# Turning on the seven-product (Winograd-style) block multiply for one group of chunks, with its weight differences and dependency lists rebuilt as scheduled jobs

A Trainium2 kernel in Tile, reviewed for correctness before it was run.

## The reference

~~~python
import numpy as np
def setup_inputs():
    B, S, D = (16, 2048, 1024)
    return {'x': np.random.randn(B, S, D).astype(np.float32), 'w': np.random.randn(D, D).astype(np.float32), 'decay': (0.9 * np.random.rand(D) + 0.05).astype(np.float32)}
def reference(x, w, decay):
    B, S, D = x.shape
    xw = x @ w
    out = np.zeros_like(xw)
    out[:, 0, :] = xw[:, 0, :].copy()
    for t in range(1, S):
        out[:, t, :] = decay[None, :] * out[:, t - 1, :] + xw[:, t, :]
    return out.astype(np.float32)
import numpy as _np_drawn
_drawn = setup_inputs
def setup_inputs():
    _np_drawn.random.seed(47498954)
    return _drawn()
~~~

## The kernel before

This version passed the check below.

~~~python
import dataclasses
import heapq
from contextlib import ExitStack
import concourse.bass as bass
import concourse.tile as tile
from concourse import mybir
from concourse._compat import with_exitstack
from concourse.masks import make_identity
FP32 = mybir.dt.float32
BF16 = mybir.dt.bfloat16
ALU = mybir.AluOpType
def _ap(ap_obj: bass.AP, new_ap, extra_offset=0):
    return dataclasses.replace(
        ap_obj,
        ap=[list(p) for p in new_ap],
        offset=ap_obj.offset + extra_offset,
    )
@with_exitstack
def kernel_body(
    ctx: ExitStack,
    tc: tile.TileContext,
    x: bass.AP,
    w: bass.AP,
    decay: bass.AP,
    out: bass.AP,
):
    nc = tc.nc
    pin = tc.keep_in_program_order
    B, S, D = x.shape
    assert w.shape == (D, D)
    NQ = 4
    P = 32
    CQ = D // NQ
    K = CQ // P
    M = K // 2
    TL = 512
    NJ = TL // P
    NC = S // TL
    R = K // 2
    CH = D // 2
    CR = CH // NQ
    OTS, XTS, SOS, HS = 3, 4, 7, 4
    FROM, TO = 34, 244
    merged = ()
    const = ctx.enter_context(tc.tile_pool(name="const", bufs=1))
    sb = ctx.enter_context(tc.tile_pool(name="sb", bufs=1))
    psp = ctx.enter_context(tc.tile_pool(name="psp", bufs=1, space=bass.MemoryType.PSUM))
    turns = {}
    def ring(pool, name, count, shape, dtype=FP32):
        i = turns[name] = turns.get(name, -1) + 1
        return pool.tile(shape, dtype, name=f"{name}{i % count}")
    def quad(q):
        return slice(q * P, (q + 1) * P)
    chunks = [(b, c * TL) for b in range(B) for c in range(NC)]
    nch = len(chunks)
    groups = [[c, c + 1] for c in range(0, nch, 2)]
    for g in groups:
        assert chunks[g[0]][0] == chunks[g[1]][0]
    dec = const.tile([128, K], FP32, name="dec")
    squares = [const.tile([128, K], FP32, name="squares")]
    wsb = const.tile([128, K, K, NQ, P], BF16, name="wsb")
    wcols = wsb.rearrange("p k (h r) q i -> p k h q r i", h=2)
    def ot_tile(nj):
        return ring(sb, "ot", OTS, [128, nj, CR])
    xb_of = {}
    xw_of = {}
    xt_of = {}
    def load(c, q, j0=0, j1=NJ):
        b, t0 = chunks[c]
        if c not in xb_of:
            xb_of[c] = ring(sb, "xb", 3, [128, NJ, CQ], BF16)
        pin(nc.gpsimd.dma_start(
            out=xb_of[c][quad(q), j0:j1],
            in_=_ap(x, [[D, P], [P * D, j1 - j0], [1, CQ]],
                    (b * S + t0 + j0 * P) * D + q * CQ)))
    def turn(c, j0=0, j1=NJ, m0=0, m1=M):
        if c not in xw_of:
            xw_of[c] = ring(sb, "xw", 2, [128, M, NJ, P, 2], BF16)
        src = xb_of[c][:, j0:j1].rearrange("p j c -> p (j c)").bitcast(FP32)
        dst = xw_of[c].rearrange("p m j i e -> p (m j i e)").bitcast(FP32)
        pin(nc.vector.transpose(
            out=dst.rearrange("p (m j i) -> p j m i", m=M, i=P)[:, j0:j1, m0:m1],
            in_=src.rearrange("p (j m c) -> p j m c", m=M, c=P)[:, :, m0:m1]))
    def part(c, copy, m0, m1, j0=0, j1=NJ):
        if c not in xt_of:
            xt_of[c] = ring(sb, "xt", XTS, [128, M, 2, TL], BF16)
        src = xw_of[c][:, m0:m1, j0:j1].rearrange("p m j i e -> p m e (j i)")
        pin(copy(out=xt_of[c][:, m0:m1, :, j0 * P:j1 * P], in_=src))
    def matmul(ps, n, k, xt, t0=0, t1=TL, start=0, pairs=None):
        if pairs is None:
            rhs = xt[:, k // 2, k % 2, t0:t1]
        else:
            rhs = pairs[:, k // 2, t0 // P:t1 // P, :, k % 2].rearrange("p j i -> p (j i)")
        lhs = wsb[:, k, n].rearrange("p q i -> p (q i)")
        pin(nc.tensor.matmul(
            out=ps[:, t0:t1] if ps.shape[1] >= t1 else ps,
            lhsT=lhs,
            rhs=rhs,
            start=(k == 0 and t0 == start),
            stop=(k == K - 1),
        ))
    last = {}
    class Tile:
        def __init__(self, g, n, ps, outlets):
            self.b, self.t0 = chunks[g[0]]
            self.T = TL * len(g)
            self.n, self.ps, self.outlets = n, ps, outlets
            self.paired = n % R != R - 1
            if len(tiles) in flips or len(tiles) - len(slots) in flips:
                self.paired = not self.paired
            self.turn = len(tiles)
            self.before = None if self.t0 == 0 else last[n]
            self.kept = self.t0 + self.T < S
            last[n] = self
        @property
        def so(self):
            if not hasattr(self, "held"):
                self.held = sb.tile([128, 2 * TL + 2], FP32, name=f"so{self.turn % SOS}")
            return self.held
        @property
        def prev(self):
            return None if self.before is None else self.before.keep
        @property
        def line(self):
            return self.so[:, 2:self.T + 2]
        def decayed(self, src, spot=None):
            if spot is None:
                h = ring(sb, "h", HS, [128, TL])
            else:
                h = sb.tile([128, TL], FP32, name=f"h{spot}")
            h = h[:, 0:self.T // 2]
            pin(nc.scalar.activation(
                out=h, in_=src, func=mybir.ActivationFunctionType.Copy,
                scale=dec[:, self.n:self.n + 1]))
            return h
        def pair(self):
            if self.paired:
                self.copy()
                self.odd()
                self.zero()
                self.join()
        def copy(self):
            pin(nc.scalar.copy(out=self.line, in_=self.ps))
        def odd(self, spot=None):
            src = self.line if self.ps is None else self.ps
            self.g = self.decayed(src[:, 0:self.T:2], spot)
        def zero(self):
            if self.before is None:
                pin(nc.gpsimd.memset(self.so[:, 1:2], 0.0))
            else:
                pin(nc.scalar.copy(out=self.so[:, 1:2], in_=self.prev))
        def join(self):
            odds = self.line[:, 1:self.T:2]
            pin(nc.gpsimd.tensor_tensor(out=odds, in0=self.g, in1=odds, op=ALU.add))
        def scan(self):
            T, n, so = self.T, self.n, self.so
            if self.paired:
                pin(nc.vector.tensor_tensor_scan(
                    out=so[:, 3:T + 2:2],
                    data0=squares[-1][:, n:n + 1].to_broadcast([128, T // 2]),
                    data1=so[:, 3:T + 2:2],
                    initial=0.0 if self.before is None else self.prev,
                    op0=ALU.mult,
                    op1=ALU.add,
                ))
            else:
                parts = self.ps if isinstance(self.ps, tuple) else (self.ps,)
                size = T // len(parts)
                for i, ps in enumerate(parts):
                    self.run(ps, i * size, size)
        def run(self, ps, t, size):
            n, so = self.n, self.so
            if t:
                before = so[:, t + 1:t + 2]
            else:
                before = 0.0 if self.before is None else self.prev
            pin(nc.vector.tensor_tensor_scan(
                out=so[:, t + 2:t + 2 + size],
                data0=dec[:, n:n + 1].to_broadcast([128, size]),
                data1=ps,
                initial=before,
                op0=ALU.mult,
                op1=ALU.add,
            ))
        def scan_half(self, half):
            size = self.T // 2
            self.run(self.ps[half], half * size, size)
        def complete(self):
            if self.paired:
                self.even()
                self.fill()
            if self.kept:
                self.save()
        def even(self, spot=None):
            self.h = self.decayed(self.so[:, 1:self.T + 1:2], spot)
        def fill(self):
            evens = self.line[:, 0:self.T:2]
            pin(nc.gpsimd.tensor_tensor(out=evens, in0=self.h, in1=evens, op=ALU.add))
        def save(self):
            self.keep = const.tile([128, 1], FP32, name=f"keep{self.n}", bufs=2)
            pin(nc.scalar.copy(out=self.keep, in_=self.so[:, self.T + 1:self.T + 2]))
        def back(self, half=None):
            n, c0 = self.n, self.n % R * P
            for outlet in self.outlets:
                if half not in (None, outlet.half):
                    continue
                t0, nj = outlet.t0, outlet.nj
                pin(nc.vector.transpose(
                    out=outlet.ot[:, :, c0:c0 + P],
                    in_=self.so[:, 2 + t0:2 + t0 + nj * P].rearrange(
                        "p (i t) -> p i t", t=P)))
                outlet.missing.remove(n)
                if not outlet.missing:
                    outlet.store(self.b, self.t0)
    class Outlet:
        def __init__(self, ns, nj, half=0, queues=(nc.sync,), pieces=1):
            self.pieces = pieces
            self.ns, self.missing, self.half = ns, set(ns), half
            self.nj, self.t0, self.queues = nj, half * nj * P, queues
        @property
        def ot(self):
            if not hasattr(self, "held"):
                self.held = ot_tile(self.nj)
            return self.held
        def store(self, b, t0):
            n0 = self.ns[0]
            c0 = n0 % R * P
            size = len(self.ns) * P
            nj = self.nj // self.pieces
            for j in range(0, self.nj, nj):
                for i, q in enumerate((0, 2, 1, 3)):
                    pin(self.queues[i % len(self.queues)].dma_start(
                        out=_ap(out, [[D, P], [P * D, nj], [1, size]],
                                (b * S + t0 + self.t0 + j * P) * D
                                + n0 // R * CH + q * CR + c0),
                        in_=self.ot[quad(q), j:j + nj, c0:c0 + size]))
    room = [ot_tile(2 * NJ).rearrange("p j c -> p (j c)") for _ in range(2)]
    size = M * CH
    stage = {(0, 0): room[0][:, 0:size],
             (0, 1): room[0][:, size:size * 3 // 2].bitcast(BF16),
             (1, 0): room[1][:, 0:size // 2].bitcast(BF16),
             (1, 1): room[1][:, size // 2:size].bitcast(BF16)}
    def load_w(queues, h, e):
        for i, q in enumerate((0, 2, 1, 3)):
            pin(queues[i % len(queues)].dma_start(
                out=stage[h, e][quad(q)].rearrange("p (m d) -> p m d", m=M),
                in_=_ap(w, [[2 * D, P], [2 * P * D, M], [1, CH]],
                        (q * CQ + e) * D + h * CH)))
    def settle(h, e, m, copy):
        src = stage[h, e][:, m * CH:(m + 1) * CH]
        pin(copy(out=wcols[:, 2 * m + e, h],
                 in_=src.rearrange("p (q r i) -> p q r i", q=NQ, r=R)))
    idle = const.tile([128, TL], BF16, name="idle")
    spare = ring(psp, "spare", 1, [128, TL])
    rows = const.tile([128, 2, P], FP32, name="rows")
    touch = const.tile([128, 1], BF16, name="touch")
    load_w((nc.sync, nc.scalar), 0, 0)
    pin(nc.vector.memset(idle, 0.0))
    pin(nc.vector.memset(rows, 0.0))
    pin(nc.scalar.copy(out=touch, in_=idle[:, 0:1]))
    gates = [const.tile([128, 128], BF16, name=f"gate{q}") for q in range(NQ)]
    for gate in gates:
        pin(nc.vector.memset(gate, 0.0))
    def spin(count, by):
        for _ in range(count):
            pin(nc.tensor.matmul(out=spare, lhsT=by, rhs=idle, start=True, stop=True))
    spin(22, idle[:, 0:128])
    H = NJ // 2
    halves = ((0, H), (H, NJ))
    for q in range(NQ):
        pin(nc.sync.dma_start(
            out=rows[q * P:q * P + R],
            in_=_ap(decay, [[P, R], [CH, 2], [1, P]], q * CR)))
    cols = const.tile([128, 2, P], FP32, name="cols")
    def load_half(i):
        for q in range(NQ):
            load(i // 2, q, *halves[i % 2])
    def spin_on(q):
        pin(nc.scalar.copy(out=gates[q][quad(q), 0:1], in_=xb_of[0][quad(q), 0, 0:1]))
        spin(3 if q < NQ - 1 else 2, gates[q])
    def load_part(i):
        load_w((nc.gpsimd,), *((0, 1), (1, 0), (1, 1))[i])
    def part_one(i, copy):
        part(i // 8, copy, i % 4, i % 4 + 1, *halves[i // 4 % 2])
    def settle_one(i, copy):
        settle(i // 8, i // 4 % 2, i % 4, copy)
    def decays(i):
        pin(nc.vector.transpose(out=cols, in_=rows))
        pin(nc.vector.tensor_copy(
            out=dec.rearrange("p (h r) -> p h r", h=2), in_=cols[:, :, 0:R]))
        square(0)
    def square(i):
        pin(nc.vector.tensor_tensor(
            out=squares[-1][:, 0:K], in0=dec, in1=dec, op=ALU.mult))
    def square_again(i):
        squares.append(ring(psp, "spare1", 1, [128, TL]))
        pin(nc.scalar.copy(out=squares[1][:, 0:K], in_=squares[0]))
    ident = const.tile([128, 128], FP32, name="ident")
    def identity(i):
        pin(nc.gpsimd.memset(ident, 0.0))
        pin(nc.gpsimd.affine_select(
            out=ident, in_=ident, compare_op=ALU.not_equal, fill=1.0, base=0,
            pattern=[[-1, 128]], channel_multiplier=1))
    def ending(i):
        b, t0 = chunks[-1]
        nb = TL // 128
        pts = [ring(psp, name, count, [128, R, 128])
               for name, count in (("spare1", 1), ("ps", 3), ("ps", 3), ("spare", 1))]
        wides = [ring(sb, *spot, [128, NQ, R, P])
                 for spot in (("xb", 3), ("xb", 3), ("xb", 3), ("h", 4))]
        def cross(blocks, rs):
            for i in blocks:
                for r in rs:
                    t = 2 + i * 128
                    pin(nc.tensor.transpose(
                        out=pts[i][:, r], in_=tiles[r - R].so[:, t:t + 128], identity=ident))
        def leave(i, copy):
            pin(copy(out=wides[i].rearrange("p q r i -> p r q i"),
                     in_=pts[i].rearrange("p r (q i) -> p r q i", q=NQ)))
            pin(nc.sync.dma_start(
                out=_ap(out, [[D, 128], [1, CH]], (b * S + t0 + i * 128) * D + CH),
                in_=wides[i].rearrange("p q r i -> p (q r i)")))
        cross((0,), range(R))
        cross((1,), range(R))
        cross((2, 3), range(R - 1))
        cross((2, 3), (R - 1,))
        for i in range(nb):
            leave(i, (nc.scalar.copy, nc.vector.tensor_copy)[i % 2])
    slots = [(g, n) for g in groups[:-1] for n in range(K)]
    slots += [([c], n) for c in groups[-1] for n in range(K)]
    tiles = []
    def turn_and_load(c):
        turn(c)
        if 2 <= c < nch - 3:
            loads.extend((c + 3, q) for q in range(NQ))
    loads = [(c, q) for c in (2, 3, 4) for q in range(NQ)]
    deeds = {
        "P": lambda s: tiles[s % len(slots)].pair(),
        "S": lambda s: tiles[s % len(slots)].scan(),
        "C": lambda s: tiles[s % len(slots)].complete(),
        "B": lambda s: tiles[s % len(slots)].back(),
        "T": turn_and_load,
        "X": lambda c: part(c, nc.scalar.copy, 0, 2),
        "Y": lambda c: part(c, nc.scalar.copy, 2, M),
        "x": lambda c: part(c, nc.vector.tensor_copy, 0, 2),
        "y": lambda c: part(c, nc.vector.tensor_copy, 2, M),
        "W": lambda i: settle_one(i, nc.vector.tensor_copy),
        "w": lambda i: settle_one(i, nc.scalar.copy),
        "M": load_half,
        "U": load_part,
        "E": lambda i: turn(i // 8, *halves[i // 4 % 2], i % 4, i % 4 + 1),
        "F": lambda i: part_one(i, nc.vector.tensor_copy),
        "G": lambda i: part_one(i, nc.scalar.copy),
        "K": spin_on,
        "D": decays,
        "d": square_again,
        "I": identity,
        "V": ending,
        "p": lambda s: tiles[s % len(slots)].copy(),
        "g": lambda s: tiles[s % len(slots)].odd(),
        "z": lambda s: tiles[s % len(slots)].zero(),
        "j": lambda s: tiles[s % len(slots)].join(),
        "a": lambda s: tiles[s % len(slots)].scan_half(0),
        "b": lambda s: tiles[s % len(slots)].scan_half(1),
        "h": lambda s: tiles[s % len(slots)].even(),
        "c": lambda s: tiles[s % len(slots)].fill(),
        "k": lambda s: tiles[s % len(slots)].save(),
        "L": lambda i: load(*loads.pop(0)) if loads else None,
    }
    agenda = {
        -99: "M0 M1 U0 M2 M3 U1 U2 w0 W1 w2 W3 K0 K1 K2 K3 E0 E1 G0 E2 G1 E3 F2 G3 E4 E5 G4 E6 G5 E7 F6 G7 W4 w5 W6 W7 D E8 E9 G8 E10 G9 E11 F10 G11 E12 L E13 G12 L E14 G13 E15 L F14 G15",
        0: "p0 z0 W8 W9 W10 W11",
        1: "g0",
        2: "L S1 L",
        3: "p2 z2 L g2 j0 S3 w12 w13 L w14 L w15 k1",
        4: "j2 B1 d k3",
        5: "p4 L S0 L g4 S2 L k0 h0 j4 B3 h2",
        6: "k2 c0 T2 c2 p5 g5 B0 L X2 L",
        7: "B2 L L Y2 T3 L z4 z5 j5 p6 S4 z6 L g6 L X3 S5 j6 S7 Y3 L S6 h4 k7 k5 c4 k4 h5 B7",
        8: "",
        9: "k6 h6 c5 B4",
        10: "p8 g8 c6 T4 z8 p9 j8 g9 B5 X4",
        11: "L j9 B6 p10 S8 L z9 z10 g10 S9 h8",
        12: "j10 Y4 S11 L c8 h9 T5 c9",
        13: "p12 L g12 B9 j12 X5 S10 L",
        14: "Y5 B8 L B11 h10 z12 c10 S13",
        15: "p14 L g14 S12 j14 T6 h12 L",
        16: "p15 c12 g15 B10 L X6 j15 B12",
        17: "z14 Y6 S14 L B13 z15 h14 S15 p16 z16 c14",
        18: "g16 T7 L h15 j16 p17 g17 B14 z17 c15 X7",
        19: "S16 j17 p18 B15 L g18 L S17 k16 h16 z18 j18",
        20: "Y7 S19 L c16 k17 h17 T8 k19 L c17",
        21: "p20 g20 L S18 j20 B17 B19",
        22: "L h18 p21 c18 B16 k18 g21 B18 z20 L j21 S20",
        23: "p22 z21 z22 S21 L h20 g22 T9 c20 h21",
        24: "X8 k21 k20 j22 S23 Y8 L c21 B20 L",
        25: "B23 k23 p24 B21 g24 z24 j24 S22 X9 z25",
        26: "p25 T10 k22 h22 g25 c22 Y9 S24 j25",
        27: "B22 p26 S25 g26 z26 j26",
        28: "S27 h25 h24 c25 S26 c24",
        29: "B27 h26 c26 T11 p28 g28 j28 B24",
        30: "p29 B25 g29 z28 j29 S28 z29 S29",
        31: "h28 p30 c28 B26 g30 h29 B28 j30 z30",
        32: "c29 S31 S30 h30 B29 c30 p32 g32 z32 j32 B30 B31 L L",
        33: "p33 g33 z33 j33 S32 h32 c32 k32 L L",
        -20: "z-20",
        -19: "p-20 g-20",
        -18: "j-20 S-19 S-20 k-19 B-19",
        -17: "h-20 k-20 c-20 S-18 k-18",
        -16: "I S-17 B-20 p-16 g-16 j-16",
        -15: "z-15 k-17 B-18 z-16",
        -14: "p-15 g-15 z-14 j-15 B-17",
        -13: "p-14 S-16 g-14 j-14 S-15 h-16 k-16 c-16",
        -12: "S-13 h-15 k-15 c-15 S-14 k-13",
        -11: "p-12 B-13 h-14 B-15 g-12 c-14 k-14 B-16",
        -10: "j-12 B-14 z-12 S-12 z-10 S-11",
        -9: "p-10 k-12 g-10 h-12 B-11 j-10 k-11",
        -8: "S-9 c-12 S-10 k-9",
        -7: "z-7 B-12 h-10 k-10 B-9 c-10 S-8",
        -6: "p-7 g-7 j-7 B-10 B-8",
        -5: "S-7 S-6 h-7 c-7",
        -4: "z-4 S-5 B-7",
        -3: "p-4 B-6 g-4 B-5 j-4",
        -2: "S-3 S-4",
        -1: "S-2 h-4 c-4 a-1 b-1 V",
    }
    flips = (1, 13, 15, -19, -18, -11, -8, -6, -3, -2)
    def perform(do):
        for deed in do:
            deeds[deed[0]](int(deed[1:] or 0))
    def outlets_at(step):
        g, n = slots[step]
        left = step - len(slots)
        both = -6 * R <= left < -2 * R
        return [Outlet(range(n, n + R), len(g) * NJ,
                       queues=(nc.sync, nc.gpsimd) if both else (nc.sync,),
                       pieces=2 if left == -2 * R else 1)]
    class Job:
        def __init__(self, engine, cost, key, do, after=(), takes=False):
            self.engine, self.cost, self.key, self.do = engine, cost, key, do
            self.after = [a if isinstance(a, tuple) else (a, 0) for a in after if a is not None]
            self.takes, self.spot, self.gives = takes, None, ()
            self.place = len(jobs)
            jobs.append(self)
    jobs = []
    def in_order():
        waiting = {job: len(job.after) for job in jobs}
        next_to = {job: [] for job in jobs}
        for job in jobs:
            for a, delay in job.after:
                next_to[a].append((job, delay))
        ready = {e: [] for e in ("pe", "dve", "act", "pool")}
        begin = dict.fromkeys(jobs, 0.0)
        idle = dict.fromkeys(ready, 0.0)
        spots = list(range(HS))
        events = [(0.0, job.place, job) for job in jobs if not job.after]
        heapq.heapify(events)
        order = []
        while events:
            now = events[0][0]
            while events and events[0][0] <= now:
                _, _, job = heapq.heappop(events)
                if isinstance(job, Job):
                    heapq.heappush(ready[job.engine], (job.key, job.place, job))
                elif job is not None:
                    spots.append(job[0])
            for e, queue in ready.items():
                if idle[e] > now:
                    continue
                kept = []
                while queue and queue[0][2].takes and not spots:
                    kept.append(heapq.heappop(queue))
                job = heapq.heappop(queue)[2] if queue else None
                for one in kept:
                    heapq.heappush(queue, one)
                if job is None:
                    continue
                if job.takes:
                    job.spot = spots.pop(0)
                order.append(job)
                job.start = now
                end = idle[e] = now + job.cost
                heapq.heappush(events, (end, -1 - len(order), None))
                for other in job.gives:
                    heapq.heappush(events, (end + GAP, -1 - len(order), (other.spot,)))
                for other, delay in next_to[job]:
                    begin[other] = max(begin[other], end + delay + (GAP if other.engine != e else 0))
                    waiting[other] -= 1
                    if not waiting[other]:
                        heapq.heappush(events, (begin[other], other.place, other))
        assert len(order) == len(jobs)
        return order
    GAP = 0.15
    LAND = 9.0
    STORED = 13.0
    PASS = 0.2158
    cost = {"p": 1.01, "g": .69, "z": .15, "j": 1.29, "S": 1.24, "D": 2.28, "h": .77, "c": 1.29,
            "k": .19, "B": 1.2, "T": 1.17, "X": 1.9, "L": .66, "half": .585, "both": .68, "sum": 1.2}
    each = R * PASS
    def merge_w(j0):
        for d, (k1, n1, k2, n2) in enumerate(((1, 0, 1, 1), (1, 1, 0, 0), (0, 0, 0, 1),
                                              (0, 1, 1, 1), (1, 0, 0, 0))):
            one, two = (wsb[:, k * R:(k + 1) * R, n::2].rearrange("p k n q i -> p n k (q i)")
                        for k, n in ((k1, n1), (k2, n2)))
            pin(nc.vector.tensor_tensor(
                out=wd[:, d, j0:j0 + 2], in0=one[:, j0:j0 + 2], in1=two[:, j0:j0 + 2],
                op=ALU.subtract))
    if merged:
        wd = const.tile([128, 5, R, R, 128], BF16, name="wd")
    def steady(outlets):
        place = {}
        starts = {}
        t = 0.0
        for s in range(FROM, len(slots)):
            c = slots[s][0][0]
            starts.setdefault(c // 2, t)
            if s < TO:
                t += (7 if c // 2 in merged else 8) * 2 * PASS
        jot = {}
        used = {}
        after_ps, after_spare = [], [None]
        stored = {}
        firsts = {}
        part_of = {}
        turned = {}
        lumps = {}
        def chunk(c):
            need = starts[c // 2] - 24 + (c % 2) * 5
            if c > 11:
                quads = [q for cc, q in loads if cc == c] if c <= 14 else range(NQ)
                got = [Job("pool", cost["L"], need - 28 + 2.5 * q, lambda c=c, q=q: load(c, q),
                           [turned.get(c - 3)]) for q in quads]
                ends = [(a, LAND) for a in got]
                for half in range(2):
                    turned[c] = Job(
                        "dve", cost["T"], need + 2 * half,
                        lambda c=c, h=half: turn(c, 0, NJ, h * M // 2, (h + 1) * M // 2),
                        ends + [turned.get(c - 1), part_of.get((c - 2, 1)), turned.get(c)])
                    part_of[c, half] = Job(
                        "act", cost["X"], need + 3 + 3 * half,
                        lambda c=c, h=half: part(c, nc.scalar.copy, h * M // 2, (h + 1) * M // 2),
                        [turned[c], part_of.get((c - 1, half)), used.get(c - XTS)])
            else:
                for half in range(2):
                    if c == 10 or c == 11:
                        part_of[c, half] = Job(
                            "act", cost["X"], need + 3 + 3 * half,
                            lambda c=c, h=half: part(c, nc.scalar.copy, h * M // 2, (h + 1) * M // 2),
                            [part_of.get((c - 1, half))])
        def solve(tile, ready, key, banks):
            s = tile.turn
            prev = place.get((tile.before.turn, "k")) if tile.before is not None else None
            gone = place.get((s - SOS, "B"))
            pos = lambda name, e, c, k, do, after, takes=False: place.setdefault(
                (s, name), Job(e, cost[c], key + k, do, after, takes))
            if not tile.paired:
                end = pos("S", "dve", "D", 1, tile.scan, ready + [gone, prev])
                banks.append(end)
            else:
                if tile.ps is not None or not tile.mixed:
                    p = pos("p", "act", "p", 0, tile.copy, ready + [gone])
                    banks.append(p)
                    ready_xs = [p]
                else:
                    ready_xs = ready
                g = pos("g", "act", "g", .5, None, ready, True)
                g.do = lambda: tile.odd(g.spot)
                banks.append(g)
                z = pos("z", "pool" if tile.before is None else "act", "z", 1, tile.zero,
                        ready_xs + [prev])
                j = pos("j", "pool", "j", 1.2, tile.join, ready_xs + [g])
                j.gives = (g,)
                S = pos("S", "dve", "S", 2.4, tile.scan, [j, prev])
                h = pos("h", "act", "h", 3.6, None, [S, z], True)
                h.do = lambda: tile.even(h.spot)
                end = pos("c", "pool", "c", 4.4, tile.fill, [h])
                end.gives = (h,)
            if tile.kept:
                pos("k", "act", "k", 3.7, tile.save, [place[s, "S"]])
            back(tile, end, key)
        def back(tile, end, key):
            s = tile.turn
            lump = s // R
            first = firsts.get(lump - 1)
            b = Job("dve", cost["B"], key + 6, tile.back,
                    [end, place.get((s, "k"))] + stored.get(lump - OTS, []) + ([first] if first else []))
            firsts.setdefault(lump, b)
            place[s, "B"] = b
            lumps.setdefault(lump, []).append((b, STORED))
            if len(lumps[lump]) == R:
                stored[lump] = lumps[lump]
        def normal(s, t):
            g, n = slots[s]
            tile = tiles[s]
            bank = len(after_ps)
            after_ps.append([])
            last_one = None
            for q in range(R):
                def do(q=q):
                    if q == 0:
                        tile.ps = psp.tile([128, 2 * TL], FP32, name=f"ps{bank % 3}")
                    for k in (2 * q, 2 * q + 1):
                        for i in range(2):
                            matmul(tile.ps[:, i * TL:(i + 1) * TL], n, k, xt_of[g[i]])
                last_one = Job("pe", each, t + q * each, do,
                               [part_of.get((c, q // 2)) for c in g] + [last_one]
                               + (after_ps[bank - 3] if bank >= 3 and q == 0 else []))
            for c in g:
                used[c] = last_one
            solve(tile, [last_one], t + R * each, after_ps[bank])
        def mixed_group(first, t):
            c0, c1 = slots[first][0]
            sx = {}
            parts = [part_of[c, half] for c in (c0, c1) for half in range(2)]
            def sums(i):
                if i == 0:
                    sx[0] = sb.tile([128, 3, 2, 2, TL], BF16, name="sx")
                a, b = xt_of[c0], xt_of[c1]
                S1, S2, S0 = (sx[0][:, k] for k in range(3))
                out, one, two = ((S1, b[:, 0:2], b[:, 2:4]), (S2, a[:, 0:2], S1),
                                 (S0, a[:, 2:4], S2), (b[:, 0:2], a[:, 0:2], b[:, 0:2]))[i]
                flat = lambda x: x.rearrange("p m e t -> p (m e t)")
                pin(nc.vector.tensor_tensor(out=flat(out), in0=flat(one), in1=flat(two), op=ALU.add))
            done = []
            for i in range(4):
                done.append(Job("dve", cost["sum"], t - 9 + i, lambda i=i: sums(i),
                                parts + done[-1:] + [used.get("sx")]))
            def product(out, xs, ws, begin):
                for k in range(R):
                    pin(nc.tensor.matmul(out=out, lhsT=ws(k), rhs=xs[:, k // 2, k % 2],
                                         start=begin and k == 0, stop=k == R - 1,
                                         skip_group_check=True))
            for j in range(R):
                two = [tiles[first + 2 * j + i] for i in range(2)]
                bank = len(after_ps)
                after_ps.append([])
                held = {}
                U = each
                t0 = t + 7 * j * U
                def w_at(k0, n):
                    return lambda k: wsb[:, k0 * R + k, n].rearrange("p q i -> p (q i)")
                def w_less(d, j=j):
                    return lambda k: wd[:, d, j, k]
                n0, n1 = 2 * j, 2 * j + 1
                xa, xb_, S = (lambda: xt_of[c0]), (lambda: xt_of[c1]), (lambda i: sx[0][:, i])
                what = {
                    "a1": ("a", lambda: S(0), w_at(0, n0), True, 0),
                    "a2": ("a", lambda: S(1), w_less(1), False, 3),
                    "b1": ("b", lambda: S(2), w_at(1, n1), True, 4),
                    "c": ("c", lambda: xb_()[:, 2:4], w_less(4), True, 5),
                    "a3": ("a", lambda: xa()[:, 0:2], w_less(2), False, 6),
                    "b2": ("b", lambda: xa()[:, 2:4], w_less(0), False, 8),
                    "a4": ("a", lambda: xb_()[:, 0:2], w_less(3), False, 9),
                }
                def mult(name, after):
                    where, xs, ws, begin, at = what[name]
                    def do():
                        if name == "a1":
                            held["ps"] = psp.tile([128, 2 * TL], FP32, name=f"ps{bank % 3}")
                        if name == "c":
                            held["c"] = psp.tile([128, TL], FP32, name="spare0")
                        product(spot(where), xs(), ws, begin)
                    return Job("pe", U, t0 + at * U, do, after)
                def spot(where, held=held):
                    return {"a": lambda: held["ps"][:, 0:TL], "b": lambda: held["ps"][:, TL:],
                            "c": lambda: held["c"]}[where]()
                def half(i, k, two=two):
                    return two[i].line[:, k * TL:(k + 1) * TL]
                def lift(i, k, where, key, after):
                    return Job("act", cost["half"], key, lambda: pin(nc.scalar.copy(
                        out=half(i, k), in_=spot(where))), after)
                def join(i, k, where, op, key, after, turned=False):
                    def do():
                        one, other = half(i, k), spot(where)
                        pin(nc.vector.tensor_tensor(
                            out=half(i, k), in0=other if turned else one,
                            in1=one if turned else other, op=op))
                    return Job("dve", cost["both"], key, do, after)
                gone = [place.get((tile.turn - SOS, "B")) for tile in two]
                at = lambda name: t0 + (what[name][4] + 1) * U - 8
                a1 = mult("a1", done + (after_ps[bank - 3] if bank >= 3 else []))
                A1 = lift(0, 1, "a", at("a1"), [a1, gone[0]])
                a2 = mult("a2", [A1])
                A2 = lift(0, 0, "a", at("a2"), [a2, gone[0]])
                b1 = mult("b1", [a1])
                B1 = lift(1, 0, "b", at("b1"), [b1, gone[1]])
                c = mult("c", [after_spare[0]])
                C = join(0, 1, "c", ALU.add, at("c"), [c, A1])
                after_spare[0] = C
                a3 = mult("a3", [A2])
                A3 = join(1, 0, "a", ALU.subtract, at("a3"), [a3, B1])
                b2 = mult("b2", [B1])
                B2 = join(0, 0, "b", ALU.subtract, at("b2"), [b2, A2], True)
                a4 = mult("a4", [A3])
                A4 = lift(1, 1, "a", at("a4"), [a4, gone[1]])
                after_ps[bank] += [B2, A4]
                used["sx"] = used[c0] = used[c1] = a4
                two[0].mixed = two[1].mixed = True
                solve(two[0], [C, B2], t0 + 10 * U, [])
                solve(two[1], [A3, A4], t0 + 11 * U, [])
        for s in range(FROM, TO):
            g, n = slots[s]
            if n % R == 0:
                outlets = outlets_at(s)
            tile = Tile(g, n, None, outlets)
            tile.mixed = False
            tile.paired = s % 4 != 3
            if g[0] // 2 in merged:
                tile.paired = True
            tiles.append(tile)
        s = FROM - 1
        tile = tiles[s]
        tile.mixed = False
        for s in (FROM - 2, FROM - 1):
            tile = tiles[s]
            end = None
            if s == FROM - 1:
                S = place[s, "S"] = Job("dve", cost["S"], -6, tile.scan)
                place[s, "k"] = Job("act", cost["k"], -5, tile.save, [S])
                h = Job("act", cost["h"], -5, None, [S], True)
                h.do = lambda h=h, tile=tile: tile.even(h.spot)
                end = Job("pool", cost["c"], -4, tile.fill, [h])
                end.gives = (h,)
            back(tile, end, -4)
        for c in (10, 11):
            chunk(c)
        s = FROM
        t = 0.0
        while s < TO:
            g, n = slots[s]
            if g[0] // 2 in merged:
                mixed_group(s, t)
                s += K
                t += 7 * R * each
            else:
                normal(s, t)
                s += 1
                t += R * each
            if s % K == 0:
                for c in g:
                    if c + 4 < nch:
                        chunk(c + 4)
        for job in in_order():
            job.do()
        loads.clear()
    perform(agenda[-99].split())
    spares = [spare] + [ring(psp, "spare1", 1, [128, TL])]
    for step, (g, n) in enumerate(slots):
        if FROM <= step < TO:
            if step == FROM:
                steady(outlets)
            continue
        T = TL * len(g)
        left = step - len(slots)
        if n % R == 0:
            outlets = outlets_at(step)
        if left == -R:
            outlets = []
        if step == 0:
            heads = [ring(psp, "ps", 3, [128, T]) for _ in range(3)]
            firsts = [ps[:, 0:TL] for ps in heads] + [spares[0]]
            seconds = [ps[:, TL:T] for ps in heads] + [spares[1]]
            for j0, j1 in halves:
                for k in range(0, K, 2):
                    for i in range(R):
                        matmul(firsts[i], i, k, xt_of[0], j0 * P, j1 * P, pairs=xw_of[0])
            for k in range(1, K, 2):
                for i in range(R):
                    matmul(firsts[i], i, k, xt_of[0])
            for k0 in range(0, K, 2):
                for i in range(R):
                    for k in (k0, k0 + 1):
                        matmul(seconds[i], i, k, xt_of[1], 0, H * P,
                               pairs=xw_of[1] if k0 < 4 else None)
            for i in range(R):
                for k in range(K):
                    matmul(seconds[i], i, k, xt_of[1], H * P, TL, H * P,
                           pairs=xw_of[1] if i < 2 else None)
        if step < R:
            ps = heads[n] if n < 3 else tuple(spares)
        else:
            if step == K + 1:
                ps = nexts
            elif len(g) == 2 or n % R < 3:
                ps = ring(psp, "ps", 3, [128, T])
            else:
                ps = ring(psp, "spare", 1, [128, TL])
            todo = [(k, l) for k in range(K) for l in range(len(g))]
            if step < K:
                todo.sort(key=lambda kl: kl[0] % 2)
            elif step == K:
                todo = []
                nexts = ring(psp, "ps", 3, [128, T])
                for l in range(len(g)):
                    for i, both in enumerate((ps, nexts)):
                        for k in range(K):
                            matmul(both[:, l * TL:(l + 1) * TL], n + i, k, xt_of.get(g[l]),
                                   pairs=xw_of[g[l]] if g[l] in (3,) else None)
            elif step == K + 1:
                todo = []
            if left == -1:
                ps = tuple(both[:, t:t + TL // 2] for t, both in zip(
                    (0, TL // 2), (ps, ring(psp, "ps", 3, [128, TL]))))
                for t, half in zip((0, TL // 2), ps):
                    for k in range(K):
                        matmul(half, n, k, xt_of[g[0]], t, t + TL // 2, t)
                todo = []
            for k, l in todo:
                matmul(ps[:, l * TL:(l + 1) * TL], n, k, xt_of[g[l]])
        tiles.append(Tile(g, n, ps, outlets))
        perform(agenda.get(step, agenda.get(left)).split())
    assert not loads
_INS = ['x', 'w', 'decay']
_OUTS = [((16, 2048, 1024), 'float32')]
def kernel(**inputs):
    import numpy as _np
    import concourse.bacc as _bacc
    import concourse.tile as _tile
    from concourse import mybir as _mybir
    from concourse.bass_utils import run_bass_kernel_spmd as _run
    nc = _bacc.Bacc("TRN2", target_bir_lowering=False, num_devices=1)
    arrays, args = {}, []
    for name in _INS:
        a = _np.ascontiguousarray(inputs[name])
        if a.dtype.kind in "iu":
            a = a.astype(_np.int64)
        arrays[f"in_{name}_dram"] = a
        args.append(nc.dram_tensor(f"in_{name}_dram", a.shape, _mybir.dt.from_np(a.dtype), kind="ExternalInput").ap())
    for i, (shape, dtype) in enumerate(_OUTS):
        dt = _mybir.dt.from_np(_np.dtype(dtype))
        args.append(nc.dram_tensor(f"out_{i}_dram", shape, dt, kind="ExternalOutput").ap())
    with _tile.TileContext(nc) as tc:
        kernel_body(tc, *args)
    r = _run(nc, [arrays], core_ids=[0])
    got = tuple(r.results[0][f"out_{i}_dram"] for i in range(len(_OUTS)))
    return got[0]
~~~

## The change

For group 8 (chunks 16 and 17, slots 64 to 71), each 2x2 block product is computed with seven half-size products instead of eight, which saves TensorE time. The weight differences become twenty small VectorE jobs that the list scheduler can fit into gaps, and the first product of every pair of tiles waits for all of them. The records of who last used `sx` and the `xt` tiles now list all seven products of the last pair of tiles.

~~~diff
--- before.py
+++ after.py
@@ -40,9 +40,9 @@
     CH = D // 2
     CR = CH // NQ
     OTS, XTS, SOS, HS = 3, 4, 7, 4
     FROM, TO = 34, 244
-    merged = ()
+    merged = (8,)
     const = ctx.enter_context(tc.tile_pool(name="const", bufs=1))
     sb = ctx.enter_context(tc.tile_pool(name="sb", bufs=1))
     psp = ctx.enter_context(tc.tile_pool(name="psp", bufs=1, space=bass.MemoryType.PSUM))
     turns = {}
@@ -494,18 +494,16 @@
     LAND = 9.0
     STORED = 13.0
     PASS = 0.2158
     cost = {"p": 1.01, "g": .69, "z": .15, "j": 1.29, "S": 1.24, "D": 2.28, "h": .77, "c": 1.29,
-            "k": .19, "B": 1.2, "T": 1.17, "X": 1.9, "L": .66, "half": .585, "both": .68, "sum": 1.2}
+            "k": .19, "B": 1.2, "T": 1.17, "X": 1.9, "L": .66, "half": .585, "both": .68, "sum": 1.2, "w": .4}
     each = R * PASS
-    def merge_w(j0):
-        for d, (k1, n1, k2, n2) in enumerate(((1, 0, 1, 1), (1, 1, 0, 0), (0, 0, 0, 1),
-                                              (0, 1, 1, 1), (1, 0, 0, 0))):
-            one, two = (wsb[:, k * R:(k + 1) * R, n::2].rearrange("p k n q i -> p n k (q i)")
-                        for k, n in ((k1, n1), (k2, n2)))
-            pin(nc.vector.tensor_tensor(
-                out=wd[:, d, j0:j0 + 2], in0=one[:, j0:j0 + 2], in1=two[:, j0:j0 + 2],
-                op=ALU.subtract))
+    differences = ((1, 0, 1, 1), (1, 1, 0, 0), (0, 0, 0, 1), (0, 1, 1, 1), (1, 0, 0, 0))
+    def differ(d, j):
+        k1, n1, k2, n2 = differences[d]
+        one, two = (wsb[:, k * R:(k + 1) * R, n + 2 * j].rearrange("p k q i -> p k (q i)")
+                    for k, n in ((k1, n1), (k2, n2)))
+        pin(nc.vector.tensor_tensor(out=wd[:, d, j], in0=one, in1=two, op=ALU.subtract))
     if merged:
         wd = const.tile([128, 5, R, R, 128], BF16, name="wd")
     def steady(outlets):
         place = {}
@@ -515,9 +513,12 @@
             c = slots[s][0][0]
             starts.setdefault(c // 2, t)
             if s < TO:
                 t += (7 if c // 2 in merged else 8) * 2 * PASS
-        jot = {}
+        weights = []
+        for i in range(5 * R if merged else 0):
+            weights.append(Job("dve", cost["w"], starts[min(merged)] - 60 + 2 * i,
+                               lambda i=i: differ(i % 5, i // 5)))
         used = {}
         after_ps, after_spare = [], [None]
         stored = {}
         firsts = {}
@@ -538,9 +539,9 @@
                         ends + [turned.get(c - 1), part_of.get((c - 2, 1)), turned.get(c)])
                     part_of[c, half] = Job(
                         "act", cost["X"], need + 3 + 3 * half,
                         lambda c=c, h=half: part(c, nc.scalar.copy, h * M // 2, (h + 1) * M // 2),
-                        [turned[c], part_of.get((c - 1, half)), used.get(c - XTS)])
+                        [turned[c], part_of.get((c - 1, half))] + used.get(c - XTS, []))
             else:
                 for half in range(2):
                     if c == 10 or c == 11:
                         part_of[c, half] = Job(
@@ -605,9 +606,9 @@
                 last_one = Job("pe", each, t + q * each, do,
                                [part_of.get((c, q // 2)) for c in g] + [last_one]
                                + (after_ps[bank - 3] if bank >= 3 and q == 0 else []))
             for c in g:
-                used[c] = last_one
+                used[c] = [last_one]
             solve(tile, [last_one], t + R * each, after_ps[bank])
         def mixed_group(first, t):
             c0, c1 = slots[first][0]
             sx = {}
@@ -623,9 +624,9 @@
                 pin(nc.vector.tensor_tensor(out=flat(out), in0=flat(one), in1=flat(two), op=ALU.add))
             done = []
             for i in range(4):
                 done.append(Job("dve", cost["sum"], t - 9 + i, lambda i=i: sums(i),
-                                parts + done[-1:] + [used.get("sx")]))
+                                parts + done[-1:] + used.get("sx", [])))
             def product(out, xs, ws, begin):
                 for k in range(R):
                     pin(nc.tensor.matmul(out=out, lhsT=ws(k), rhs=xs[:, k // 2, k % 2],
                                          start=begin and k == 0, stop=k == R - 1,
@@ -677,9 +678,9 @@
                             in1=one if turned else other, op=op))
                     return Job("dve", cost["both"], key, do, after)
                 gone = [place.get((tile.turn - SOS, "B")) for tile in two]
                 at = lambda name: t0 + (what[name][4] + 1) * U - 8
-                a1 = mult("a1", done + (after_ps[bank - 3] if bank >= 3 else []))
+                a1 = mult("a1", done + weights + (after_ps[bank - 3] if bank >= 3 else []))
                 A1 = lift(0, 1, "a", at("a1"), [a1, gone[0]])
                 a2 = mult("a2", [A1])
                 A2 = lift(0, 0, "a", at("a2"), [a2, gone[0]])
                 b1 = mult("b1", [a1])
@@ -693,9 +694,9 @@
                 B2 = join(0, 0, "b", ALU.subtract, at("b2"), [b2, A2], True)
                 a4 = mult("a4", [A3])
                 A4 = lift(1, 1, "a", at("a4"), [a4, gone[1]])
                 after_ps[bank] += [B2, A4]
-                used["sx"] = used[c0] = used[c1] = a4
+                used["sx"] = used[c0] = used[c1] = [a1, a2, b1, c, a3, b2, a4]
                 two[0].mixed = two[1].mixed = True
                 solve(two[0], [C, B2], t0 + 10 * U, [])
                 solve(two[1], [A3, A4], t0 + 11 * U, [])
         for s in range(FROM, TO):
@@ -739,9 +740,10 @@
             if s % K == 0:
                 for c in g:
                     if c + 4 < nch:
                         chunk(c + 4)
-        for job in in_order():
+        order = in_order()
+        for job in order:
             job.do()
         loads.clear()
     perform(agenda[-99].split())
     spares = [spare] + [ring(psp, "spare1", 1, [128, TL])]
~~~

## The check

The check is the build for the chip, then a run in the instruction-level simulator with its race detector on. The run must end, and the outputs must be finite and agree with the reference within bounds. The ways it can end:

A. it passes
B. a data race: two accesses to the same memory (SBUF, PSUM or DRAM) that nothing orders, a PSUM bank conflict among them
C. a semaphore race: a wait that different increments can meet, or an increment or clear that is not ordered with a wait and can change what the wait sees
D. deadlock or hang: instructions wait on each other for ever, whether the build finds the cycle, the simulator stops, or the run times out
E. NaN or inf turns up in an output or on the way
F. wrong values: finite, but they differ from the reference by more than the check allows
G. a read of memory that was never written or still holds another tile's data, or an access out of bounds
H. the build refuses the kernel: no space, an operand or instruction that the hardware rules do not allow, or a check of the builder such as low-precision accumulation
I. the chip stops the program with an error

## The review, before the run

**Algebra: sound.**
- `sums` gives S1=A21+A22, S2=A11+S1, S0=A12+S2, and A11+A21 in place of A21.
- Since `S(i)` indexes `sx[0][:, i]`, `S(0)` is S1 and `S(2)` is S0.
- Expanding the stores gives C21=A21B11+A22B21, C12=A11B12+A12B22, C11=A11B11+A12B21 and C22=A21B12+A22B22.
- The `differences` table and the `n + 2 * j` index agree with `w_less`.

**Space: tight.**
- The `const` pool holds about 20,064 B per partition and `sb` about 159,968 B.
- `wd` adds 20,480 B and `sx` 12,288 B, for a total near 212,800 B.
- The Trainium skill's SBUF page leaves about 208 KiB (212,992 B), so this fits by under 200 B.
- PSUM stays at 8 banks. `spare0` is free in the steady part.

**Engine rules: safe.** Each `join` has one PSUM input. The a, b and c accumulators sit in separate banks, so a `start` in one does not disturb another.

**Job graph: safe.** Dependencies only point to jobs already created, so `in_order` ends. `weights`, `done` and `used` are lists wherever they are concatenated. `differ` binds `i=i`. `wsb` is settled by step 3.

**Least trusted: the closures in `mixed_group`.** Everything inside `for j in range(R)` is built first. It runs only later, in `for job in order: job.do()`.
- `mult.do` reads `held`, `bank` and `spot`. `lift` and `join` read `half` and `spot`. All of these are locals of `mixed_group`, rebound on every trip.
- The defaults in `spot(where, held=held)` and `half(i, k, two=two)` do not help, because the names `spot` and `half` are themselves looked up late.
- When the jobs run, all four trips therefore use the objects of j=3.

With numbers:
- The banks of the four trips are 30 to 33. Late `bank` is 33, so every `a1` makes a new `ps0`. In the scheduled order `a1` of j=1 can precede `a3`, `b2` and `a4` of j=0. Those then accumulate into the wrong tile.
- `half` always names tiles 70 and 71. Every `lift` and `join` of the group writes their `so` tiles.
- Tiles 64 to 69 get no product at all. `g` for tile 64 calls `odd`, which reads `self.line` of an `so` tile that no product wrote.

The slot order then closes a cycle:
- Tile 71 uses `so1` (71 % 7), and so does tile 64 (64 % 7).
- Tile 71's `so1` is now first written by `B1` of j=0, before tile 64's `so1` is first written by its `z` or `j` on GpSimd.
- The tag has one slot, and tile 71's accessors run to `B` of 71, which needs `c` of 71 on GpSimd.
- GpSimd is pinned in program order, and tile 64's `z` and `j` come long before `c` of 71.
- So tile 64's first write waits for a release that lies behind it on its own engine.

A second knot is likely:
- `A1` of j=0 needs `so0` for tile 70 while tile 63 still holds it until its `back`. The guard listed is `gone` for tile 57, not 63.
- `C` of j=0 (key about t−2.8) probably precedes `B` of 63 (key about t+6) on VectorE, and `C` needs `A1`.

Slots are resolved at build, so the build should find the deadlock before the simulator reaches the wrong data. If the builder rejects reads of unwritten tiles while tracing, the failure would show as that read instead.

**Smaller doubt.** `used[c0]` keeps only the seven jobs of j=3. A late product of j=2 would not hold back chunk 20, although the keys make that unlikely.

Chances: A 3%, B 1%, C 0%, D 64%, E 3%, F 4%, G 18%, H 6%, I 1%.

Forecast: D.

## The result

The version deadlocked.

~~~text
DeadlockException: Deadlock detected!
Tile so0_2304 (needed by I-2305, InstTensorScalarPtr from kernel.py::177) is waiting for a slot of tag 'so0' (without tag= or offset=, a tile's tag is its name) of pool 'sb' (bufs=1); all of that tag's slots are held by so0_2293.
Tile so1_2345 (needed by I-2346, InstMemset from kernel.py::149) is waiting for a slot of tag 'so1' (without tag= or offset=, a tile's tag is its name) of pool 'sb' (bufs=1); all of that tag's slots are held by so1_2295.
Tile ps0_2332 (needed by I-2333, InstMatmult from kernel.py::631) is waiting for a slot of tag 'ps0' (without tag= or offset=, a tile's tag is its name) of pool 'psp' (bufs=1); all of that tag's slots are held by ps0_2283.
If the tiles on a line above must be live at the same time, raise bufs= for their tag or give some of them another tag.
  line 834, in kernel: with _tile.TileContext(nc) as tc:
~~~

## Why

**Where the fault is.** The closures in `mixed_group` are at fault. The changed line `merged = (8,)` lets that function run. With `merged = ()` it was never called, so the check that passed did not exercise these older lines.

The loop `for j in range(R):` builds jobs for four trips, and they run later in `for job in order:`. The closures that `lift` and `join` build look up `half` and `spot` when they run, and the inner `do` of `mult` looks up `held`, `bank` and `spot`. All are locals of `mixed_group`, rebound on each trip, so each of these product, lift and join jobs sees the objects of j=3. The default in `def half(i, k, two=two):` does not help, because the name `half` itself is late. `half(0, ...)` therefore always means tile 70 and `half(1, ...)` always means tile 71.

**First line, `so0`.**
- Line 177 is the scan in `run`, so the waiter is an unpaired tile. In the steady part that means turn % 4 == 3, and `so0` means turn % 7 == 0: turns 35, 63, 91 and so on. Beside group 8 this is 63.
- Its job waits for `gone`, the `B` of 56, so the holder is not 56. It is 70.
- Code order: the holder `so0_2293` comes first, the waiter `so0_2304` after it.
- The guard of trip 0's `A1` is `B` of 57, because it was computed for tile 64. Nothing makes that write, which lands in tile 70, wait for tile 63.
- The holder is freed only after its last access, `back` of 70. That needs `B2` of j=3, which comes after `a1` of j=3, and that waits for `after_ps[30]`: `B2` and `A4` of trip 0, and so all of trip 0's a-products. Three of those, twelve matmuls, come after `A1`, and the ids from 2294 to 2305 leave no room for them.
- `back` therefore stands behind the scan of 63 on VectorE, which `pin` keeps in program order. The scan waits for an instruction behind it on its own engine.

**Second line, `so1`.**
- Line 149 is the memset in `zero`, and the tile is created just before it. In an unmerged steady group the copy `p` touches the `so` tile before `z`. With right bindings a lift or join would do so in group 8 as well.
- A memset as first user of an `so1` tile therefore fits only tile 64, which no lift reached.
- `A1` of trip 0 had already waited for `B` of 57, so the holder is 71.
- Code order: `so1_2295` first, `so1_2345` after it. Freeing 71 needs its `fill` on GpSimd, behind tile 64's memset on the same engine.

**Third line, `ps0`.** Line 631 is the matmul in `product`. The trips have banks 30 to 33, but the late `bank` is 33, so every `a1` asks for `ps0`. The numbers do not by themselves say which trip owns each of these two tiles. This line may only follow from the other two.

**Repair.** No run of a repair is shown. The smallest one the evidence supports is to make the loop body a function, so that each trip owns its names (not run):

```
def two_tiles(j):
    ...  # the present loop body
for j in range(R):
    two_tiles(j)
```

Then `A1` of trip 0 writes tile 64, for which its guard `B` of 57 is right, and the banks become 0, 1, 2, 0 modulo 3. Raising `bufs=`, as the message suggests, could at most silence it: the products would still go to tiles 70 and 71.

The rewritten `differ`, the `weights` jobs, the `"w"` cost and the lists in `used` write no tile that the report names, though the new VectorE jobs can shift the order that `in_order` gives.

**Not settled.** Nothing shows whether the version passes once the names are bound. Open points are the thin SBUF margin, `used[c0]` keeping only the last trip's products, and `c` of trip 0, which has no dependency at all in the job graph.

## On a chip

The build stops, so no program reaches a chip. By the code, the binding fault would do harm wherever it ran: the products meant for tiles 64 to 69 would be written into tiles 70 and 71, giving wrong output. This rests on the code alone; no chip run is shown.

## The review in hindsight

The review was right. The deciding step was to ask when each name is read: the review wrote "Everything inside `for j in range(R)` is built first", and then saw that "the names `spot` and `half` are themselves looked up late". From there, 71 % 7 and 64 % 7 gave the `so1` collision with GpSimd waiting for itself, which matches the memset line of the report.

There is a real flaw in the second knot: "`A1` of j=0 needs `so0` for tile 70 while tile 63 still holds it until its `back`". The report has it the other way round. Tile 70 holds `so0`, and tile 63's scan waits.

The review assumed that tile 63 takes its slot before `A1` runs. Tile 63 is unpaired (63 % 4 == 3), so no `p` copy claims its `so` early; its first write is its own scan on VectorE. Nothing orders that scan before `A1`, whose guard is `B` of 57. The knot was on the right slot and the right pair of tiles, and the forecast did not depend on its direction.

## What to carry to other kernels

When a loop builds jobs that run later, list every name that each closure reads at run time, helper functions included: a default argument on a helper does not fix which helper the name finds. When a switch turns on a path that was off in the passing version, review the whole path and not only the changed lines. With slots named by turn modulo a count, check that tiles sharing a slot are first written in turn order, and that no waiter stands ahead of its holder's last access on a pinned engine.
